# A change to a kernel

A Trainium2 kernel in raw Bass. Each change is traced through the code before it is run; then its result is given, and at the end why.

## The inputs

From the reference program:

~~~python
D_MODEL = 1024
BATCH = 1
SEQ = 256
DEPTH = 2
DEC_BATCH = 1
DEC_SEQ = 32
PAST_LEN = 512
CHUNK = 64
MIX_WIDTH = D_MODEL
C_CONV = MIX_WIDTH // 2
CONV_WIDTH = 31
N_HEADS = 8
HEAD_DIM = (MIX_WIDTH - C_CONV) // N_HEADS
ATT_WIDTH = N_HEADS * HEAD_DIM
N_IDX_HEADS = 8
IDX_DIM = 64
MAX_TOPK = 256
Q_BLOCK = 128
D_FF = 2816
ROPE_THETA = 10000.0
EPS = 1e-6
ATT_SCALE = HEAD_DIM ** -0.5
IDX_SCALE = IDX_DIM ** -0.5
IDX_HEAD_SCALE = N_IDX_HEADS ** -0.5
IN_COLS = 2 * C_CONV + 3 * ATT_WIDTH + N_IDX_HEADS * IDX_DIM + IDX_DIM + N_IDX_HEADS
kernel_name = 'hymba_conformer_dsa_stream_step'
_drawn_inputs = setup_inputs
def setup_inputs(seed: int = 0) -> dict:
    key = jax.random.key(seed)
    ks = jax.random.split(key, 24)
    f32 = jnp.float32
    def nrm(k, shape, scale):
        return jax.random.normal(k, shape, f32) * scale
    def gain(k, shape):
        return 1.0 + 0.02 * jax.random.normal(k, shape, f32)
    return {
        'x_prompt': nrm(ks[0], (BATCH, SEQ, D_MODEL), 1.0),
        'x_sample': nrm(ks[1], (DEC_BATCH, DEC_SEQ, D_MODEL), 1.0),
        'cache_k': nrm(ks[2], (DEPTH, DEC_BATCH, PAST_LEN, N_HEADS, HEAD_DIM), 1.0),
        'cache_v': nrm(ks[3], (DEPTH, DEC_BATCH, PAST_LEN, N_HEADS, HEAD_DIM), 1.0),
        'cache_kidx': nrm(ks[4], (DEPTH, DEC_BATCH, PAST_LEN, IDX_DIM), 1.0),
        'state_conv': nrm(ks[5], (DEPTH, DEC_BATCH, CONV_WIDTH - 1, C_CONV), 0.5),
        'ffn1_norm_pre': gain(ks[6], (DEPTH, D_MODEL)),
        'ffn1_norm_post': gain(ks[7], (DEPTH, D_MODEL)),
        'ffn1_w_up': nrm(ks[8], (DEPTH, D_MODEL, 2 * D_FF), D_MODEL ** -0.5),
        'ffn1_w_down': nrm(ks[9], (DEPTH, D_FF, D_MODEL), D_FF ** -0.5),
        'mix_norm_pre': gain(ks[10], (DEPTH, D_MODEL)),
        'mix_norm_post': gain(ks[11], (DEPTH, D_MODEL)),
        'w_in': nrm(ks[12], (DEPTH, D_MODEL, IN_COLS), D_MODEL ** -0.5),
        'conv_w': nrm(ks[13], (DEPTH, CONV_WIDTH, C_CONV), CONV_WIDTH ** -0.5),
        'conv_b': nrm(ks[14], (DEPTH, C_CONV), 0.02),
        'conv_ln_g': gain(ks[15], (DEPTH, C_CONV)),
        'conv_ln_b': nrm(ks[16], (DEPTH, C_CONV), 0.02),
        'w_out': nrm(ks[17], (DEPTH, MIX_WIDTH, D_MODEL), MIX_WIDTH ** -0.5),
        'ffn2_norm_pre': gain(ks[18], (DEPTH, D_MODEL)),
        'ffn2_norm_post': gain(ks[19], (DEPTH, D_MODEL)),
        'ffn2_w_up': nrm(ks[20], (DEPTH, D_MODEL, 2 * D_FF), D_MODEL ** -0.5),
        'ffn2_w_down': nrm(ks[21], (DEPTH, D_FF, D_MODEL), D_FF ** -0.5),
    }
def setup_inputs(seed=0):
    import zlib
    import numpy as np
    out = dict(_drawn_inputs(seed))
    spreads = {}
    factors = {'ffn2_norm_pre': 3.009, 'ffn2_norm_post': 3.907}
    for name, (base, spread) in spreads.items():
        noise = np.random.default_rng([zlib.crc32(name.encode()), seed]).standard_normal(out[name].shape)
        drawn = base * np.exp(spread * noise) if base else spread * noise
        out[name] = __import__('jax').numpy.asarray(drawn.astype(out[name].dtype))
    for name, factor in factors.items():
        out[name] = (out[name] * factor).astype(out[name].dtype)
    return out
~~~

## The kernel

This version passes the check below. Parts that the changes do not touch are left out, as marked.

~~~python
from contextlib import ExitStack
import numpy as np
import concourse.bass as bass
from concourse import mybir
F32 = mybir.dt.float32
F32R = mybir.dt.float32r
ALU = mybir.AluOpType
ACT = mybir.ActivationFunctionType
P = 128
D = 1024
SEQ = 256
DEC = 32
T = SEQ + DEC
PAST = 512
SKEYS = PAST + DEC
DEPTH = 2
DFF = 2816
KD = D // P
KF = DFF // P
CC = 512
CT = CC // P
TAPS = 31
HIST = TAPS - 1
HEADS = 8
HD = 64
CHUNK = 64
THETA = 10000.0
TOPK_P = min(256, SEQ // 4)
TOPK_S = min(256, SKEYS // 4)
EPS = 1e-6
STRIP = 256
NEG = -1.0e30
BARRED = -1.0e38
TAKEN = -3.0e38
# ... lines 35 to 40 stand in the diff
EXT = HIST + SEQ + HIST + DEC
CO = EXT - HIST
SAMPLE_AT = SEQ + HIST
U_UP, U_DOWN, U_IN, U_OUT = 4 * UP_STEPS, 24, 24, 8
U_LAYER = 2 * (U_UP + U_DOWN) + U_IN + U_OUT
QUAD = P // 4
TQ = (TAPS + 3) // 4
GROUPS = CC // QUAD
SPAN = CO + 4 * (TQ - 1)
SPAN0 = (0, P, T - P)
KEEP_BUSY = 6
MERGED = 5
# ... lines 53 to 55 left out
QI, A, G, Q, K, V = 0, 4, 8, 12, 16, 20
def ffn_unit(f):
    return (f // 2) * U_LAYER + (f % 2) * (U_UP + U_DOWN + U_IN + U_OUT)
def mix_unit(m):
    return m * U_LAYER + U_UP + U_DOWN
def gain(n, l, c):
    return (n * DEPTH + l) * KD + c
def cvec(n, l, ct):
    return 6 * DEPTH * KD + (n * DEPTH + l) * CT + ct
def build(nc, ins, consts, outs):
    (y_prompt, y_sample, prompt_k, prompt_v, prompt_ki, prompt_conv,
     sample_k, sample_v, sample_ki, sample_conv) = outs
    with ExitStack() as ctx:
# ... lines 69 to 71 left out
        at = [0]
        def sb(name, shape, dt=F32):
            size = int(np.prod(shape[1:])) * 4
            t = nc.alloc_sbuf_tensor_at(name, list(shape), dt, offset=BASE + at[0])
            at[0] += (size + 31) // 32 * 32
            assert at[0] <= SIZE - 64, (name, at[0])
            return t
        def sem(name):
            return ctx.enter_context(nc.semaphore(name))
        raw = sb("raw", [P, 2, 8, STRIP])
        whi = sb("whi", [P, 4, 8, P], F32R)
        wlo = sb("wlo", [P, 4, 8, P], F32R)
        x = sb("x", [P, KD, T])
        hh = sb("hh", [P, KD, T], F32R)
        hl = sb("hl", [P, KD, T], F32R)
# ... lines 87 to 103 left out
        proj_at = at[0]
        proj = sb("proj", [P, 24 * T])
        ident = sb("ident", [P, P])
        ones = sb("ones", [P, P])
# ... lines 108 to 110 left out
        par = sb("par", [P, 120])
        tap4 = sb("tap4", [P, DEPTH * GROUPS * TQ])
# ... lines 113 to 129 left out
        at[0] = g_at
# ... lines 131 to 139 left out
        at[0] = kc_at
# ... lines 141 to 146 left out
        at[0] = g_at
        sqx = sb("sqx", [P, KD, T])
        at[0] = rel_at
        prob = sb("prob", [P, 2, SKEYS])
        at[0] = ropa_at
        probP = sb("probP", [P, 4, 384])
        assert at[0] <= kc_at
        at[0] = g_at
        pairT = sb("pairT", [P, 4, 384])
        assert at[0] <= rel_at
        at[0] = proj_at
        krow = sb("krow", [P, 3, CC])
        crow = sb("crow", [HIST, 2, CC])
        assert at[0] <= proj_at + Q * T * 4
        at[0] = proj_at + QI * T * 4
        rep.append(sb("rep1", [P, 4, 2, SPAN]))
        assert at[0] <= proj_at + Q * T * 4
        at[0] = proj_at + Q * T * 4
        kidx = sb("kidx", [P, 4, 2 * HD])
        wtail = sb("wtail", [P, KD, WIDX])
# ... lines 167 to 172 stand in the diff
        assert at[0] <= proj_at + 24 * T * 4
        at[0] = shared_a
        probT = sb("probT", [P, 2, 640])
# ... lines 176 to 183 stand in the diff
        def bank(b, rows=slice(0, P), lo=0, n=T):
            return ps[rows, 512 * b + lo:512 * b + lo + n]
        const_in = sem("const_in")
        ident_in = sem("ident_in")
# ... lines 188 to 193 stand in the diff
        x_T = sem("x_T")
        loaded = [sem("loaded0"), sem("loaded1")]
        hi_ready = sem("hi_ready")
        lo_ready = sem("lo_ready")
        w_used = sem("w_used")
        x_ready = sem("x_ready")
        sq_ready = sem("sq_ready")
# ... lines 201 to 205 left out
        hh_ready = sem("hh_ready")
        hl_ready = sem("hl_ready")
# ... lines 208 to 241 left out
        lg_done = sem("lg_done")
        rel_ready = sem("rel_ready")
        rel_used = sem("rel_used")
        glu_r = sem("glu_r")
        sig_ready = sem("sig_ready")
        u_ready = sem("u_ready")
        st_T = sem("st_T")
# ... lines 249 to 255 stand in the diff
        yc_saved = sem("yc_saved")
        mu_done = sem("mu_done")
        dev_ready = sem("dev_ready")
        csq_ready = sem("csq_ready")
        csq_used = sem("csq_used")
        croot_ready = sem("croot_ready")
        cn_ready = sem("cn_ready")
# ... lines 263 to 286 left out
        ms_ready = sem("ms_ready")
        w_of = {0: ("ffn1_w_up", "ffn1_w_down"), 1: ("ffn2_w_up", "ffn2_w_down")}
        def strip_view(w, l, r0, rows, c0):
            return ins[w][l, r0:r0 + rows, :].rearrange("(k p) n -> p k n", p=P)[:, :, bass.ds(c0, STRIP)]
        block = ctx.enter_context(nc.Block())
        @block.sync
        def _(sp):
            def load(q, wait, src, n=8):
                sp.wait_ge(lo_ready, wait)
                sp.dma_start(raw[:, q, 0:n, :], src).then_inc(loaded[q], 16)
# ... lines 297 to 301 left out
            def down_step(f, i):
                w = w_of[f % 2][1]
                u = ffn_unit(f) + U_UP
                for r in range(6):
                    d, part = divmod(r, 3)
                    load(r % 2, u + 12 * i + 2 * r - 2,
                         strip_view(w, f // 2, part * 8 * P, PARTS[part] * P, (2 * i + d) * STRIP), PARTS[part])
            def in_step(m, i, c0):
                u = mix_unit(m)
                load(0, u + 4 * i - 2, strip_view("w_in", m, 0, D, c0))
                load(1, u + 4 * i, strip_view("w_in", m, 0, D, c0 + STRIP))
            def replicate(b):
                for j in range(4):
# ... lines 315 to 327 stand in the diff
                    m = f // 2
                    up_step(f, 1)
                    sp.wait_ge(crow_ready, 2 * m + 2)
                    sp.wait_ge(krow_ready, 3 * m + 3)
                    sp.dma_start(prompt_conv[m, 0], crow[:, 0, :]).then_inc(late_out, 16)
                    sp.dma_start(sample_conv[m, 0], crow[:, 1, :]).then_inc(late_out, 16)
                    sp.dma_start(prompt_k[m, 0].rearrange("(j p) h d -> p j (h d)", p=P), krow[:, 0:2, :]).then_inc(late_out, 16)
                    sp.dma_start(sample_k[m, 0].rearrange("p h d -> p (h d)"), krow[0:DEC, 2, :]).then_inc(late_out, 16)
                with sp.Fori(2 if f % 2 else 1, UP_STEPS) as i:
                    up_step(f, i)
                if f % 2 == 0:
                    m = f // 2
                    kix = ins["cache_kidx"][m, 0].rearrange("(j p) d -> p j d", p=P)
                    w_tail = ins["w_in"][m].rearrange("(k p) n -> p k n", p=P)[:, :, KI_COL:KI_COL + WIDX]
                    sp.wait_ge(lo_ready, ffn_unit(f) + U_UP - 2)
                    sp.dma_start(wtail[:], w_tail).then_inc(tail_in, 16)
                    sp.dma_start(kidx[:, :, 0:HD], kix).then_inc(kidx_in, 16)
                    sp.dma_start(kidx[:, :, HD:2 * HD], kix).then_inc(kidx_in, 16)
                    sp.dma_start(statein[:], ins["state_conv"][m, 0]).then_inc(state_in, 16)
                with sp.Fori(0, 2) as i:
                    down_step(f, i)
                if f % 2 == 0:
                    in_step(m, 0, QI_COL)
                    in_step(m, 1, 0)
                    sp.wait_ge(x_ready, 8 * (3 * m + 1) + 1)
                    sp.dma_start(kc[:], ins["cache_k"][m, 0].rearrange("(j p) h d -> p j (h d)", p=P)).then_inc(kc_in, 16)
                    sp.dma_start(vc[:], ins["cache_v"][m, 0].rearrange("(j p) h d -> p j (h d)", p=P)).then_inc(vc_in, 16)
                    with sp.Fori(2, 5) as i:
                        in_step(m, i, (i - 1) * 2 * STRIP)
                    sp.wait_ge(u_ready, 4 * m + 4)
                    sp.wait_ge(st_ready, m + 1)
                    sp.wait_ge(kcT_done, 4 * m + 4)
# ... lines 360 to 366 left out
                    sp.wait_ge(vrow_ready, 3 * m + 3)
                    sp.wait_ge(kirow_ready, m + 1)
                    sp.dma_start(prompt_v[m, 0].rearrange("(j p) h d -> p j (h d)", p=P), vrow[:, 0:2, :]).then_inc(rows_out, 16)
                    sp.dma_start(sample_v[m, 0].rearrange("p h d -> p (h d)"), vrow[0:DEC, 2, :]).then_inc(rows_out, 16)
                    sp.dma_start(prompt_ki[m, 0].rearrange("(j p) d -> p j d", p=P), kirow[:, 0:2, :]).then_inc(rows_out, 16)
                    sp.dma_start(sample_ki[m, 0], kirow[0:DEC, 2, :]).then_inc(rows_out, 16)
            for half in range(2):
                cols = slice(half * 512, (half + 1) * 512)
                for tt, (t0, n) in enumerate(TOK):
                    sp.wait_ge(yrow_ready, 3 * half + tt + 1)
                    dst = y_prompt[0, t0:t0 + n, cols] if tt < 2 else y_sample[0, :, cols]
                    sp.dma_start(dst, xrow[0:n, tt, cols]).then_inc(y_out, 16)
            sp.wait_ge(y_out, 16 * 6)
            sp.wait_ge(rows_out, 16 * 4 * DEPTH)
            sp.wait_ge(late_out, 16 * 4 * DEPTH)
        @block.scalar
        def _(act):
# ... lines 384 to 388 left out
            def split_hi(unit, raw_slot, split_slot, half, raw_count, n=8, old=True):
                act.wait_ge(loaded[raw_slot], 16 * raw_count)
                if old:
                    act.wait_ge(w_used, unit - 3)
                act.activation(whi[:, split_slot, 0:n, :], raw[:, raw_slot, 0:n, half * P:(half + 1) * P],
                               ACT.Copy).then_inc(hi_ready, 1)
            def split_quad(u0, i, rel, down_raw=None, old=True):
                q, half = divmod(rel, 2)
                split_hi(u0 + 4 * i + rel, q, rel, half, u0 // 4 + i + 1, 8, old)
            def split_x(s, hq, g, between=None):
                for c in range(KD):
                    if between is not None:
                        between(c)
                    act.wait_ge(x_ready, 8 * s + c + 1)
                    act.activation(hh[:, c, :], x[:, c, :], ACT.Copy, scale=par[:, g + c:g + c + 1]).then_inc(hh_ready, 1)
                    act.activation(sqx[:, c, :], x[:, c, :], ACT.Square).then_inc(sq_ready, 1)
            def pre_root(s):
                act.wait_ge(sx_done, s + 1)
                act.activation(root[:], bank(6), ACT.Sqrt, bias=epsc[:, 0:1], scale=1.0 / D).then_inc(root_ready, 1)
            def post_root(s, half_step):
                k = 4.0 if half_step else 1.0
                act.wait_ge(ss_done, s + 1)
                act.activation(rcol[:], ps[:].rearrange("p (b n) -> p b n", b=8)[:, 5:8, 0], ACT.Sqrt,
                               bias=epsc[:, 1:2] if half_step else epsc[:, 0:1], scale=k / D).then_inc(root_ready, 1)
            def save_y(s, c, b, slot, unit):
                act.wait_ge(w_used, unit + 1)
                act.wait_ge(acc_ready, 9 * s + c + 1)
                act.activation(ysq[:, slot * T:(slot + 1) * T], bank(b), ACT.Square).then_inc(ysq_ready, 1)
                act.activation(y[:, bass.ds(c * T, T)], bank(b), ACT.Copy).then_inc(y_saved, 1)
            def sqrt_table():
                link(act.activation(stat[:, 80:81], epsc[:, 0:1], ACT.Sqrt))
            def ffn(f, s):
                u = ffn_unit(f)
                def up_step(i, first):
                    if first:
                        split_quad(u + 4, i, 0)
                        split_quad(u + 4, i, 1)
                        pre_root(s)
                    for j in range(2):
# ... lines 428 to 430 left out
                        if not first:
                            split_quad(u + 4, i, j)
                    for j in range(2):
                        split_quad(u + 4, i, 2 + j)
                        act.wait_ge(gt_ready, KF * f + 2 * i + j + 1)
                        act.activation(ghi[:, bass.ds((2 * i + j) * T, T)], gt[:, j * T:(j + 1) * T],
                                       ACT.Copy).then_inc(ghi_ready, 1)
# ... lines 438 to 443 stand in the diff
                    jj = j + 4
                    if jj < 12:
                        r, half = divmod(jj, 2)
                        split_hi(ud + 12 * i + jj, r % 2, jj % 4, half, ud // 4 + 3 * i + r // 2 + 1, PARTS[r % 3])
                    elif not last:
                        r, half = divmod(jj - 12, 2)
                        split_hi(ud + 12 * i + jj, r % 2, jj % 4, half, ud // 4 + 3 * i + 3 + r // 2 + 1, 8)
# ... lines 451 to 457 left out
                if f % 2 == 0:
                    act.wait_ge(tail_in, 16 * (f // 2 + 1))
                    act.activation(wthi[:], wtail[:], ACT.Copy).then_inc(tail_hi, 1)
                down_step(1, f == 2 * DEPTH - 1)
                post_root(s, True)
            def save_rows(m, c):
                if c in (1, 2):
                    tt = c - 1
                    act.wait_ge(krow_T, 3 * m + tt + 1)
                    act.activation(krow[:, tt, :], bank(tt, n=CC), ACT.Copy).then_inc(krow_ready, 1)
                if c == 3:
                    act.wait_ge(krow_T, 3 * m + 3)
                    act.activation(krow[0:DEC, 2, :], bank(2, slice(64, 64 + DEC), n=CC), ACT.Copy).then_inc(krow_ready, 1)
                if c in (4, 5):
                    g = c - 4
                    act.wait_ge(crow_T, 2 * m + g + 1)
                    act.activation(crow[:, g, :], bank(2, slice(32 * g, 32 * g + HIST), n=CC), ACT.Copy).then_inc(crow_ready, 1)
            def save_cached(m, c):
# ... lines 476 to 478 left out
                act.activation(kiTs[:, 0:PAST], bank(7, n=PAST), ACT.Copy).then_inc(kiTs_ready, 1)
            def mixer(m, s):
                u = mix_unit(m)
                def save_proj(k, n):
                    act.wait_ge(w_used, u + k + 1)
                    act.activation(proj[:, k * T:(k + 1) * T], bank(PROJ_BANK[k // 4] + k % 4),
                                   ACT.Copy).then_inc(proj_saved, 1)
# ... lines 486 to 490 left out
                act.activation(wiT[HD:WIDX, :], bank(4, slice(HD, WIDX)), ACT.Copy).then_inc(tail_saved, 1)
# ... lines 492 to 497 left out
                act.activation(kiTs[:, PAST:SKEYS], kiT[:, SEQ:T], ACT.Copy).then_inc(kiTs_ready, 1)
                save_proj(A, 0)
                split_next(A)
                for g in range(2):
                    act.wait_ge(lgS_done, 2 * m + g + 1)
                    act.activation(relS[:, g, :], bank(4 + 2 * g, n=SKEYS), ACT.Relu,
                                   scale=(HD * HEADS) ** -0.5).then_inc(relS_ready, 1)
                for h in range(HEADS):
                    b = INDEX_BANKS[h % 4]
                    act.wait_ge(lg_done, 8 * m + h + 1)
                    act.activation(bank(b, n=384), bank(b, n=384), ACT.Relu,
                                   scale=(HD * HEADS) ** -0.5).then_inc(rel_ready, 1)
# ... lines 510 to 571 left out
                def save_att(hp):
                    act.wait_ge(pv_done, 10 * m + (3, 6, 8, 10)[hp])
                    act.activation(y[:, (4 + hp) * T:(4 + hp) * T + SEQ], bank(2 + hp % 2, n=SEQ),
                                   ACT.Copy).then_inc(att_saved, 1)
                    act.wait_ge(att_saved, 5 * m + 2 + hp)
                    act.activation(hh[:, 4 + hp, :], y[:, (4 + hp) * T:(5 + hp) * T], ACT.Copy).then_inc(hh_ready, 1)
# ... lines 578 to 622 left out
                act.activation(cinv[:], bank(7), ACT.Sqrt, bias=epsc[:, 0:1], scale=1.0 / CC).then_inc(croot_ready, 1)
                link(act.activation(stat[:, 80:81], epsc[:, 0:1], ACT.Silu))
                save_att(3)
                for ct in range(CT):
                    act.wait_ge(cn_ready, 4 * m + ct + 1)
                    link(act.activation(y[:, ct * T:(ct + 1) * T], y[:, ct * T:(ct + 1) * T], ACT.Silu,
                                        bias=par[:, cvec(2, m, ct):cvec(2, m, ct) + 1],
                                        scale=par[:, cvec(1, m, ct):cvec(1, m, ct) + 1]))
                    act.activation(hh[:, ct, :], y[:, ct * T:(ct + 1) * T], ACT.Copy).then_inc(hh_ready, 1)
                sqrt_table()
                uo = u + U_IN
                for i in range(2):
                    for j in range(4):
                        if i == 0:
                            split_quad(uo + 4, i, j)
                        save_y(s, 4 * i + j, j if i else 4 + j, j % 2, uo + 4 * i + j)
                        if i:
# ... lines 640 to 665 stand in the diff
                ffn(2 * l, 3 * l)
                split_x(3 * l + 1, 4 * l + 1, gain(2, l, 0), between=lambda c: save_cached(l, c))
                mixer(l, 3 * l + 1)
                split_x(3 * l + 2, 4 * l + 3, gain(4, l, 0), between=lambda c: save_rows(l, c))
                act.wait_ge(rows_out, 16 * 4 * (l + 1))
                ffn(2 * l + 1, 3 * l + 2)
            for n in range(6):
                half, tt = divmod(n, 3)
                act.wait_ge(yT_done, n + 1)
                k = TOK[tt][1]
                act.activation(xrow[0:k, tt, half * 512:(half + 1) * 512], bank(n, slice(0, k), n=512),
                               ACT.Copy).then_inc(yrow_ready, 1)
        @block.vector
        def _(dve):
# ... lines 680 to 684 left out
            def split_lo(unit, raw_slot, split_slot, half, n=8):
                dve.wait_ge(hi_ready, unit + 1)
                cols = slice(half * P, (half + 1) * P)
                dve.tensor_tensor(wlo[:, split_slot, 0:n, :], raw[:, raw_slot, 0:n, cols],
                                  whi[:, split_slot, 0:n, :].bitcast(F32), ALU.subtract).then_inc(lo_ready, 1)
            def split_quad(u0, i, rel):
                q, half = divmod(rel, 2)
                split_lo(u0 + 4 * i + rel, q, rel, half)
            def low_x(hq, g, c):
                dve.wait_ge(hh_ready, 8 * hq + c + 1)
                dve.scalar_tensor_tensor(out=hl[:, c, :], in0=x[:, c, :], scalar=par[:, g + c:g + c + 1],
                                         in1=hh[:, c, :].bitcast(F32), op0=ALU.mult, op1=ALU.subtract).then_inc(hl_ready, 1)
# ... lines 697 to 712 left out
            def split_last(u, half):
                if half == 0:
                    dve.wait_ge(hi_ready, u + 4)
                k = slice(4 * half, 4 * half + 4)
                dve.tensor_tensor(wlo[:, 3, k, :], raw[:, 1, k, P:2 * P], whi[:, 3, k, :].bitcast(F32),
                                  ALU.subtract).then_inc(lo_ready if half else last_lo, 1)
            def residual(s, g, hq_next, g_next, last=None):
# ... lines 720 to 726 left out
                def gained(c):
                    if c >= 2:
                        dve.wait_ge(x_ready, 8 * (s + 1) + c - 1)
                    dve.scalar_tensor_tensor(out=upd[:, (c % 2) * T:(c % 2 + 1) * T], in0=y[:, c * T:(c + 1) * T],
                                             scalar=par[:, g + c:g + c + 1], in1=bank(6, lo=8),
                                             op0=ALU.mult, op1=ALU.mult).then_inc(dve_chain, 1)
# ... lines 733 to 756 left out
            def ffn(f, s, g, hq_next, g_next):
# ... lines 758 to 792 left out
                def down_step(i, last):
                    for d in range(2):
                        for j in range(6):
# ... lines 796 to 799 left out
                            r, half = divmod(jj % 12, 2)
# ... lines 801 to 811 left out
            def mixer(m, s, g, hq_next, g_next):
# ... lines 813 to 956 left out
                def low_mix(k, c):
                    dve.wait_ge(hh_ready, 8 * (4 * m + 2) + k + 1)
                    dve.tensor_tensor(hl[:, c, :], y[:, c * T:(c + 1) * T], hh[:, c, :].bitcast(F32),
                                      ALU.subtract).then_inc(hl_ready, 1)
# ... lines 961 to 971 left out
                for tt, (t0, n) in enumerate(TOK):
                    dve.wait_ge(vrow_T, 3 * m + tt + 1)
                    dve.tensor_scalar(vrow[0:n, tt, :], bank(1 + tt, slice(0, n), n=CC), rtok[0:n, tt:tt + 1], None,
                                      ALU.mult).then_inc(vrow_ready, 1)
# ... lines 976 to 993 left out
                for ct in range(CT):
                    yc = y[:, ct * T:(ct + 1) * T]
                    dve.scalar_tensor_tensor(out=yc, in0=bank(5), scalar=-1.0 / CC, in1=yc,
                                             op0=ALU.mult, op1=ALU.add).then_inc(dev_ready, 1)
# ... lines 998 to 1003 left out
                for ct in range(CT):
                    yc = y[:, ct * T:(ct + 1) * T]
                    dve.tensor_tensor(yc, yc, cinv[:], ALU.mult).then_inc(cn_ready, 1)
                low_mix(3, 7)
                for ct in range(CT):
                    low_mix(4 + ct, ct)
                clear_acc(s)
                for rel in range(4):
                    split_quad(u + U_IN + 4, 0, rel)
                    add_sq(s, rel, rel % 2)
                for rel in range(4):
                    split_quad(u + U_IN + 4, 1, rel)
                    if rel < 3:
                        add_sq(s, 4 + rel, rel % 2)
                residual(s, g, hq_next, g_next)
            dve.memset(ones[:], 1.0)
            dve.memset(epsc[:, 0:1], EPS)
# ... lines 1021 to 1035 stand in the diff
                following = (4 * l + 4, gain(0, l + 1, 0)) if l < DEPTH - 1 else (None, None)
                ffn(2 * l + 1, 3 * l + 2, gain(5, l, 0), *following)
        @block.gpsimd
        def _(pool):
            def split_lo(unit, raw_slot, split_slot, half):
                pool.wait_ge(hi_ready, unit + 1)
                cols = slice(half * P, (half + 1) * P)
                pool.tensor_tensor(wlo[:, split_slot, :, :], raw[:, raw_slot, :, cols],
                                   whi[:, split_slot, :, :].bitcast(F32), ALU.subtract).then_inc(lo_ready, 1)
# ... lines 1045 to 1057 stand in the diff
                if 4 * m + ct >= 2:
                    pool.wait_ge(conv_done, 4 * m + ct - 1)
                n = (m * CT + ct) * 4 * TQ
                eye = stack[:].rearrange("p (o c) -> p o c", o=1).to_broadcast([P, 4 * TQ, QUAD])
                tap = tap4[:, n:n + 4 * TQ].rearrange("p (n o) -> p n o", o=1).to_broadcast([P, 4 * TQ, QUAD])
                pool.tensor_tensor(wconv[:, ct % 2, :, :], eye, tap, ALU.mult).then_inc(wconv_ready, 1)
# ... lines 1064 to 1070 stand in the diff
                pool.wait_ge(lo_ready, u + 4)
                step(u + 4, 0)
                pool.wait_ge(r_ready, 3 * m + 2)
                if m:
                    pool.wait_ge(rope_done, 13 * m)
                pool.tensor_tensor(cosR[:], cosT[:], rinv[:], ALU.mult).then_inc(cos_ready, 1)
                pool.tensor_tensor(sinR[:], sinT[:], rinv[:], ALU.mult).then_inc(cos_ready, 1)
                with pool.Fori(1, 6) as i:
# ... lines 1079 to 1082 left out
        def _(pe):
            def triple(out, slot, k, hi, lo, start, stop):
                pe.matmul(out, wlo[:, slot, k, :], hi, start=start, stop=False)
                pe.matmul(out, whi[:, slot, k, :], lo, start=False, stop=False)
                return pe.matmul(out, whi[:, slot, k, :], hi, start=False, stop=stop)
            def sum_squares(s):
                pe.wait_ge(accx_ready, s + 1)
                pe.matmul(bank(6), ones[:], accx[:], start=True, stop=True).then_inc(sx_done, 1)
# ... lines 1091 to 1132 left out
            def first_step(u0, hq, banks, order=range(KD), s=None, m=None, halves=None, merged=MERGED):
                if halves is None:
                    pe.wait_ge(lo_ready, u0 + 4)
                else:
                    pe.wait_ge(lo_ready, u0 + 3)
                    pe.wait_ge(last_lo, halves)
                if m is not None:
                    pe.wait_ge(tail_lo, m + 1)
                for n, k in enumerate(order[:merged]):
                    if halves is not None and n == 4:
                        pe.wait_ge(lo_ready, u0 + 4)
                    pe.wait_ge(hh_ready, 8 * hq + n + 1)
                    for rel in range(4):
                        pe.matmul(bank(banks[rel]), wlo[:, rel, k, :], hh[:, k, :], start=(n == 0), stop=False)
                        pe.matmul(bank(banks[rel]), whi[:, rel, k, :], hh[:, k, :], start=False, stop=False)
                    pe.wait_ge(hl_ready, 8 * hq + n + 1)
                    for rel in range(4):
                        pe.matmul(bank(banks[rel]), whi[:, rel, k, :], hl[:, k, :], start=False, stop=False)
                    if m is not None:
                        tail(k)
                if m is not None:
                    for k in range(merged, KD):
                        pe.wait_ge(hl_ready, 8 * hq + k + 1)
                        last = tail(k)
                    last.then_inc(tail_done, 1)
                for rel in range(4):
                    for n, k in enumerate(order[merged:], merged):
                        if rel == 0:
                            pe.wait_ge(hl_ready, 8 * hq + n + 1)
                        last = triple(bank(banks[rel]), rel, k, hh[:, k, :], hl[:, k, :], False, n == KD - 1)
                    last.then_inc(w_used, 1)
                    if rel == (3 if m is None else 2) and s is not None:
                        sum_squares(s)
            def up_step(f, i, second=False):
                u = ffn_unit(f)
                for rel in range(4):
                    if second and f % 2 and rel < 3:
                        if rel < 2:
                            pe.wait_ge(krow_ready, 3 * (f // 2) + rel + 1)
                        else:
                            pe.wait_ge(crow_ready, 2 * (f // 2) + 2)
                    pe.wait_ge(lo_ready, u + 4 * i + rel + 1)
                    if rel == 3 or not second:
                        pe.wait_ge(gr_ready if rel < 2 else up_ready, KF * f + 2 * i + rel % 2 - 1)
                    for k in range(KD):
                        last = triple(bank(rel), rel, k, hh[:, k, :], hl[:, k, :], k == 0, k == KD - 1)
                    last.then_inc(w_used, 1)
            def down_step(f, s, i, first):
                ud = ffn_unit(f) + U_UP
                for d in range(2):
                    for part in range(3):
                        for col in range(2):
                            j = 6 * d + 2 * part + col
                            pe.wait_ge(lo_ready, ud + 12 * i + j + 1)
                            if part == 0:
                                if first:
                                    pe.wait_ge(gr_ready if d == 0 else up_ready, KF * f + KF)
                                else:
                                    pe.wait_ge(y_saved, 8 * s + 4 * i + 2 * d + col - 3)
                            if first and d == 0 and col == 0:
                                pe.wait_ge(glo_ready, KF * f + 8 * part + PARTS[part])
                            for k in range(PARTS[part]):
                                kk = 8 * part + k
# ... lines 1196 to 1206 stand in the diff
            def mixer(m, s, hq):
                u = mix_unit(m)
                def in_part(j, b, ks):
                    for k in ks:
                        last = triple(bank(b), j % 4, k, hh[:, k, :], hl[:, k, :], k == 0, k == KD - 1)
                    if ks[-1] == KD - 1:
                        last.then_inc(w_used, 1)
                def in_unit(j, b):
                    pe.wait_ge(lo_ready, u + j + 1)
                    in_part(j, b, range(KD))
# ... lines 1217 to 1475 left out
                pe.wait_ge(dev_ready, 4 * m + 4)
                pe.wait_ge(croot_ready, m + 1)
                uo = u + U_IN
                first_step(uo, 4 * m + 2, (4, 5, 6, 7), (4, 5, 6, 7, 0, 1, 2, 3))
                for rel in range(4):
                    pe.wait_ge(lo_ready, uo + 4 + rel + 1)
                    for k in range(KD):
# ... lines 1483 to 1507 stand in the diff
                ffn(2 * l + 1, 3 * l + 2, 4 * l + 3)
            for n in range(6):
                half, tt = divmod(n, 3)
                pe.wait_ge(x_ready, 8 * 6 + 4 * (half + 1))
                t0, k = TOK[tt]
                for c in range(4):
                    last = pe.transpose(bank(n, slice(0, k), c * P, P), x[:, 4 * half + c, t0:t0 + k], ident[:])
                last.then_inc(yT_done, 1)
_INS = ["x_prompt", "x_sample", "cache_k", "cache_v", "cache_kidx", "state_conv", "ffn1_norm_pre",
        "ffn1_norm_post", "ffn1_w_up", "ffn1_w_down", "mix_norm_pre", "mix_norm_post", "w_in", "conv_w", "conv_b",
        "conv_ln_g", "conv_ln_b", "w_out", "ffn2_norm_pre", "ffn2_norm_post", "ffn2_w_up", "ffn2_w_down"]
_OUTS = [(1, SEQ, D), (1, DEC, D), (DEPTH, 1, SEQ, HEADS, HD), (DEPTH, 1, SEQ, HEADS, HD), (DEPTH, 1, SEQ, HD),
         (DEPTH, 1, HIST, CC), (DEPTH, 1, DEC, HEADS, HD), (DEPTH, 1, DEC, HEADS, HD), (DEPTH, 1, DEC, HD),
         (DEPTH, 1, HIST, CC)]
def shape_constants():
# ... lines 1523 to 1526 left out
    half = np.arange(P) % (HD // 2)
# ... lines 1528 to 1533 left out
    return {"ident": np.eye(P, dtype=f), "swap": swap, "stack": np.tile(np.eye(DEC, dtype=f), (4, 1)),
            "cosT": np.ascontiguousarray(np.cos(angle).astype(f)[:, half].T),
            "sinT": np.ascontiguousarray(np.sin(angle).astype(f)[:, half].T)}
def kernel(**inputs):
# ... lines 1538 to 1540 left out
    arrays, ins, consts = {}, {}, {}
    for name in _INS:
        a = np.ascontiguousarray(inputs[name])
        arrays[f"in_{name}"] = a
        ins[name] = nc.dram_tensor(f"in_{name}", a.shape, mybir.dt.from_np(a.dtype), kind="ExternalInput").ap()
    for name, a in shape_constants().items():
        arrays[f"const_{name}"] = a
        consts[name] = nc.dram_tensor(f"const_{name}", a.shape, F32, kind="ExternalInput").ap()
# ... lines 1549 to 1552 left out
~~~

## The check

Each version is built for the chip and then run in the instruction-level simulator with its race detector on. The run must end, and the outputs must be finite and agree with the reference within bounds. A version can fail by a data race, a semaphore race, a deadlock, NaN or inf, wrong values, a read of memory that it has not written, or a refusal by the build. The simulator fills memory that was never written with NaN and refuses most reads of bytes that still belong to an earlier tile.

## Change 1, to the kernel above

~~~diff
--- before.py
+++ after.py
@@ -35,6 +35,9 @@
 assert TOPK_P % 8 == 0 and TOPK_S % 8 == 0
 TOK = [(0, 128), (128, 128), (256, 32)]
 UP_STEPS = DFF // STRIP
+HEAD_BANK = (0, 1, 2, 6)
+LOW_SPLIT = 3
+WARM_UP = 10
 QI_COL = 5 * CC
 KI_COL = QI_COL + CC
 WIDX = HD + HEADS
@@ -167,6 +170,8 @@
         assert at[0] <= proj_at + K * T * 4
         at[0] = proj_at + K * T * 4
         kiTs = sb("kiTs", [P, SKEYS])
+        taprow = sb("taprow", [P, DEPTH, P])
+        assert at[0] <= proj_at + V * T * 4
         at[0] = proj_at + V * T * 4
         wthi = sb("wthi", [P, KD, WIDX], F32R)
         wtlo = sb("wtlo", [P, KD, WIDX], F32R)
@@ -176,8 +181,9 @@
         assert at[0] <= g_at
         at[0] = g_at
         xrow = sb("xrow", [P, 3, D])
+        gain0 = sb("gain0", [KD, P])
+        par0 = sb("par0", [P, KD])
         prow = sb("prow", [120, P])
-        trow = sb("trow", [TQ, DEPTH, GROUPS, 4, QUAD])
         sqx0 = sb("sqx0", [P, KD, T])
         assert at[0] <= g_end
         ps = ctx.enter_context(nc.psum_tensor("ps", [P, 8 * 512], F32))
@@ -188,6 +194,11 @@
         taps_in = sem("taps_in")
         taps_T = sem("taps_T")
         x_in = sem("x_in")
+        xcol_in = [sem(f"xcol_in{b}") for b in range(4)]
+        gate0_in = sem("gate0_in")
+        up0_in = sem("up0_in")
+        gain0_in = sem("gain0_in")
+        head_lo = sem("head_lo")
         par_in = sem("par_in")
         par_T = sem("par_T")
         par_ready = sem("par_ready")
@@ -249,7 +260,7 @@
         st_ready = sem("st_ready")
         crow_T = sem("crow_T")
         crow_ready = sem("crow_ready")
-        trow_zero = sem("trow_zero")
+        taprow_zero = sem("taprow_zero")
         rep_in = [sem("rep_in0"), sem("rep_in1")]
         wconv_ready = sem("wconv_ready")
         conv_done = sem("conv_done")
@@ -315,13 +326,36 @@
                     for g in range(4):
                         sp.dma_start(rep[b][QUAD * j:QUAD * (j + 1), g, :, :],
                                      ext[QUAD * g:QUAD * (g + 1), 2 * b:2 * b + 2, j:j + SPAN]).then_inc(rep_in[b], 16)
+            def x_block(b):
+                cols = slice(2 * b * P, 2 * (b + 1) * P)
+                sp.dma_start(xrow[:, 0:2, cols],
+                             ins["x_prompt"][0, :, cols].rearrange("(j p) d -> p j d", p=P)).then_inc(xcol_in[b], 16)
+            def first_unit(rel, signal):
+                q, half = divmod(rel, 2)
+                w = ins["ffn1_w_up"][0].rearrange("(k p) n -> p k n", p=P)
+                sp.dma_start(raw[:, q, :, half * P:(half + 1) * P],
+                             w[:, :, bass.ds(q * DFF + half * P, P)]).then_inc(signal, 16)
             for f in range(2 * DEPTH):
                 if f == 0:
-                    sp.dma_start(xrow[:, 0:2, :], ins["x_prompt"][0].rearrange("(j p) d -> p j d", p=P)).then_inc(x_in, 16)
+                    x_block(0)
                     sp.dma_start(xrow[0:DEC, 2, :], ins["x_sample"][0]).then_inc(x_in, 16)
-                    sp.wait_ge(ident_in, 16)
-                    sp.dma_start(raw[:, 0], strip_view("ffn1_w_up", 0, 0, D, 0)).then_inc(loaded[0], 16)
-                    sp.dma_start(raw[:, 1], strip_view("ffn1_w_up", 0, 0, D, DFF)).then_inc(loaded[1], 16)
+                    first_unit(0, gate0_in)
+                    x_block(1)
+                    first_unit(1, loaded[0])
+                    x_block(2)
+                    x_block(3)
+                    first_unit(2, up0_in)
+                    first_unit(3, loaded[1])
+                    for n, name in enumerate(("ffn1_norm_pre", "ffn1_norm_post", "mix_norm_pre", "mix_norm_post",
+                                              "ffn2_norm_pre", "ffn2_norm_post")):
+                        r = gain(n, 0, 0)
+                        sp.dma_start(prow[r:r + DEPTH * KD, :],
+                                     ins[name].rearrange("l (c p) -> (l c) p", p=P)).then_inc(par_in, 16)
+                    for n, name in enumerate(("conv_b", "conv_ln_g", "conv_ln_b")):
+                        r = cvec(n, 0, 0)
+                        sp.dma_start(prow[r:r + DEPTH * CT, :],
+                                     ins[name].rearrange("l (c p) -> (l c) p", p=P)).then_inc(par_in, 16)
+                    sp.wait_ge(head_lo, 4)
                 else:
                     up_step(f, 0)
                 if f % 2:
@@ -438,6 +472,9 @@
                 up_step(0, True)
                 with act.Fori(1, UP_STEPS) as i:
                     up_step(i, False)
+                if f == 0:
+                    act.wait_ge(taps_T, 1)
+                    act.activation(tap4[:], bank(5, n=DEPTH * GROUPS * TQ), ACT.Copy).then_inc(par_ready, 1)
                 sqrt_table()
                 ud = u + U_UP
                 def ahead(i, j, last):
@@ -640,26 +677,33 @@
                             split_quad(uo + 4, i, j)
                 post_root(s, False)
             act.dma_start(ident[:], consts["ident"]).then_inc(ident_in, 16)
-            for n, name in enumerate(("ffn1_norm_pre", "ffn1_norm_post", "mix_norm_pre", "mix_norm_post",
-                                      "ffn2_norm_pre", "ffn2_norm_post")):
-                r = gain(n, 0, 0)
-                act.dma_start(prow[r:r + DEPTH * KD, :], ins[name].rearrange("l (c p) -> (l c) p", p=P)).then_inc(par_in, 16)
-            for n, name in enumerate(("conv_b", "conv_ln_g", "conv_ln_b")):
-                r = cvec(n, 0, 0)
-                act.dma_start(prow[r:r + DEPTH * CT, :], ins[name].rearrange("l (c p) -> (l c) p", p=P)).then_inc(par_in, 16)
+            act.dma_start(gain0[:], ins["ffn1_norm_pre"][0].rearrange("(c p) -> c p", p=P)).then_inc(gain0_in, 16)
+            def head_hh(c):
+                act.wait_ge(x_T, c + 1)
+                act.activation(hh[:, c, :], bank(HEAD_BANK[c % 4]), ACT.Copy, scale=par0[:, c:c + 1]).then_inc(hh_ready, 1)
+            def head_hi(rel, landed):
+                q, half = divmod(rel, 2)
+                act.wait_ge(landed, 16)
+                act.activation(whi[:, rel, :, :], raw[:, q, :, half * P:(half + 1) * P], ACT.Copy).then_inc(hi_ready, 1)
             act.wait_ge(par_T, 1)
-            act.activation(par[:], bank(6, n=120), ACT.Copy).then_inc(par_ready, 1)
+            act.activation(par0[:], bank(3, n=KD), ACT.Copy).then_inc(par_ready, 1)
             act.wait_ge(par_ready, 1)
-            for c in range(KD):
-                act.wait_ge(x_ready, c + 1)
-                act.activation(hh[:, c, :], x[:, c, :], ACT.Copy, scale=par[:, c:c + 1]).then_inc(hh_ready, 1)
-            act.wait_ge(ms_ready, 1)
-            for rel in range(4):
-                split_quad(0, 0, rel, old=False)
+            head_hh(0)
+            head_hi(0, gate0_in)
+            head_hh(1)
+            head_hi(1, loaded[0])
+            for c in range(2, 5):
+                head_hh(c)
+            head_hi(2, up0_in)
+            for c in range(5, KD):
+                head_hh(c)
+            head_hi(3, loaded[1])
+            act.wait_ge(par_T, 2)
+            act.activation(par[:], bank(7, n=120), ACT.Copy).then_inc(par_ready, 1)
+            act.wait_ge(par_ready, 2)
+            act.wait_ge(x_ready, KD)
             for c in range(KD):
                 act.activation(sqx0[:, c, :], x[:, c, :], ACT.Square).then_inc(sq_ready, 1)
-            act.wait_ge(taps_T, 1)
-            act.activation(tap4[:], bank(1, n=DEPTH * GROUPS * TQ), ACT.Copy).then_inc(par_ready, 1)
             for l in range(DEPTH):
                 if l:
                     split_x(3 * l, 4 * l, gain(0, l, 0))
@@ -1021,15 +1065,27 @@
             dve.memset(epsc[:, 1:2], 4.0 * EPS)
             dve.memset(ext[:, :, EXT:EXT + 1], 0.0)
             dve.memset(ext[:, :, 0:HIST], 0.0).then_inc(ms_ready, 1)
+            def head_copy(c):
+                dve.wait_ge(x_T, c + 1)
+                dve.tensor_copy(x[:, c, :], bank(HEAD_BANK[c % 4])).then_inc(x_ready, 1)
+            def head_hl(c):
+                dve.wait_ge(hh_ready, c + 1)
+                dve.wait_ge(x_ready, c + 1)
+                dve.scalar_tensor_tensor(out=hl[:, c, :], in0=x[:, c, :], scalar=par0[:, c:c + 1],
+                                         in1=hh[:, c, :].bitcast(F32), op0=ALU.mult, op1=ALU.subtract).then_inc(hl_ready, 1)
+            def head_low(rel):
+                dve.wait_ge(hi_ready, rel + 1)
+                q, half = divmod(rel, 2)
+                dve.tensor_tensor(wlo[:, rel, 0:LOW_SPLIT, :], raw[:, q, 0:LOW_SPLIT, half * P:(half + 1) * P],
+                                  whi[:, rel, 0:LOW_SPLIT, :].bitcast(F32), ALU.subtract).then_inc(lo_ready, 1)
             for c in range(KD):
-                dve.wait_ge(x_T, c + 1)
-                dve.tensor_copy(x[:, c, :], bank(c % 4)).then_inc(x_ready, 1)
-            dve.wait_ge(par_ready, 1)
-            dve.wait_ge(x_ready, KD)
-            for c in range(KD):
-                low_x(0, gain(0, 0, 0), c)
-            for rel in range(4):
-                split_quad(0, 0, rel)
+                head_copy(c)
+                if c:
+                    head_hl(c - 1)
+                if c in (1, 2, 5, 7):
+                    head_low((1, 2, 5, 7).index(c))
+            head_hl(KD - 1)
+            dve.wait_ge(par_ready, 2)
             for l in range(DEPTH):
                 ffn(2 * l, 3 * l, gain(1, l, 0), 4 * l + 1, gain(2, l, 0))
                 mixer(l, 3 * l + 1, gain(3, l, 0), 4 * l + 3, gain(4, l, 0))
@@ -1045,13 +1101,19 @@
             def step(u0, i):
                 for rel in range(4):
                     split_lo(u0 + 4 * i + rel, rel // 2, rel, rel % 2)
-            pool.memset(trow[:], 0.0).then_inc(trow_zero, 1)
-            pool.wait_ge(trow_zero, 1)
+            for rel in range(4):
+                pool.wait_ge(hi_ready, rel + 1)
+                q, half = divmod(rel, 2)
+                pool.tensor_tensor(wlo[:, rel, LOW_SPLIT:KD, :], raw[:, q, LOW_SPLIT:KD, half * P:(half + 1) * P],
+                                   whi[:, rel, LOW_SPLIT:KD, :].bitcast(F32), ALU.subtract).then_inc(head_lo, 1)
+            pool.memset(taprow[:], 0.0).then_inc(taprow_zero, 1)
+            pool.wait_ge(taprow_zero, 1)
             for l in range(DEPTH):
-                for j in range(4):
-                    n = len(range(j, TAPS, 4))
-                    pool.dma_start(trow[0:n, l, :, j, :],
-                                   ins["conv_w"][l, j:TAPS:4, :].rearrange("k (g c) -> k g c", c=QUAD)).then_inc(taps_in, 16)
+                for q in range(TQ):
+                    n = min(4, TAPS - 4 * q)
+                    pool.dma_start(taprow[q:P:TQ, l, 0:n * QUAD].rearrange("g (j c) -> g j c", c=QUAD),
+                                   ins["conv_w"][l, 4 * q:4 * q + n, :].rearrange("j (g c) -> g j c",
+                                                                                  c=QUAD)).then_inc(taps_in, 16)
             for name, dst in (("swap", swap), ("cosT", cosT), ("sinT", sinT), ("stack", stack)):
                 pool.dma_start(dst[:], consts[name]).then_inc(const_in, 16)
             def conv_weights(m, ct):
@@ -1064,7 +1126,7 @@
             for m in range(DEPTH):
                 u = mix_unit(m)
                 if m == 0:
-                    pool.wait_ge(par_ready, 2)
+                    pool.wait_ge(par_ready, 3)
                     pool.wait_ge(const_in, 16 * 4)
                 conv_weights(m, 0)
                 conv_weights(m, 1)
@@ -1196,11 +1258,57 @@
                                 last = triple(bank(2 * d + col), j % 4, k, ghi[:, kk * T:(kk + 1) * T],
                                               glo[:, kk * T:(kk + 1) * T], kk == 0, kk == KF - 1)
                             last.then_inc(w_used, 1)
+            def x_chunk(c):
+                if c % 2 == 0:
+                    pe.wait_ge(xcol_in[c // 2], 16)
+                if c >= 4:
+                    pe.wait_ge(x_ready, c - 3)
+                    pe.wait_ge(hh_ready, c - 3)
+                for tt, (t0, n) in enumerate(TOK):
+                    last = pe.transpose(bank(HEAD_BANK[c % 4], lo=t0, n=n), xrow[0:n, tt, c * P:(c + 1) * P], ident[0:n, 0:n])
+                last.then_inc(x_T, 1)
+            def head_step():
+                banks = (4, 5, 7, 3)
+                for k in range(KD):
+                    pe.wait_ge(hh_ready, k + 1)
+                    for rel in range(2):
+                        if k == 0:
+                            pe.wait_ge(lo_ready, rel + 1)
+                        if k == LOW_SPLIT:
+                            pe.wait_ge(head_lo, rel + 1)
+                        pe.matmul(bank(banks[rel]), wlo[:, rel, k, :], hh[:, k, :], start=(k == 0), stop=False)
+                        pe.matmul(bank(banks[rel]), whi[:, rel, k, :], hh[:, k, :], start=False, stop=False)
+                    if k + 4 < KD:
+                        x_chunk(k + 4)
+                    pe.wait_ge(hl_ready, k + 1)
+                    for rel in range(2):
+                        last = pe.matmul(bank(banks[rel]), whi[:, rel, k, :], hl[:, k, :], start=False, stop=(k == KD - 1))
+                        if k == KD - 1:
+                            last.then_inc(w_used, 1)
+                pe.wait_ge(par_in, 16 * 9)
+                pe.transpose(bank(7, n=120), prow[:], ident[0:120, 0:120]).then_inc(par_T, 1)
+                pe.wait_ge(par_ready, 2)
+                for rel in range(2, 4):
+                    pe.wait_ge(lo_ready, rel + 1)
+                    for k in range(KD):
+                        if k == LOW_SPLIT:
+                            pe.wait_ge(head_lo, rel + 1)
+                        last = triple(bank(banks[rel]), rel, k, hh[:, k, :], hl[:, k, :], k == 0, k == KD - 1)
+                    last.then_inc(w_used, 1)
+                sum_squares(0)
             def ffn(f, s, hq):
-                first_step(ffn_unit(f), hq, (4, 5, 7, 3), s=s, halves=3 * f // 2 - 1 if f and f % 2 == 0 else None, merged=6)
+                if f == 0:
+                    head_step()
+                else:
+                    first_step(ffn_unit(f), hq, (4, 5, 7, 3), s=s, halves=3 * f // 2 - 1 if f % 2 == 0 else None, merged=6)
                 up_step(f, 1, second=True)
                 with pe.Fori(2, UP_STEPS) as i:
                     up_step(f, i)
+                if f == 0:
+                    pe.wait_ge(taps_in, 16 * TQ * DEPTH)
+                    for l in range(DEPTH):
+                        last = pe.transpose(bank(5, lo=l * P, n=P), taprow[:, l, :], ident[:])
+                    last.then_inc(taps_T, 1)
                 down_step(f, s, 0, True)
                 down_step(f, s, 1, False)
                 sum_y(s, None if f % 2 else f // 2)
@@ -1483,25 +1591,15 @@
                         last = triple(bank(rel), rel, k, hh[:, k, :], hl[:, k, :], k == 0, k == KD - 1)
                     last.then_inc(w_used, 1)
                 sum_y(s, rows=m)
+            pe.wait_ge(ms_ready, 1)
+            for _ in range(WARM_UP):
+                pe.matmul(bank(6, n=P), ones[:], ones[:], start=True, stop=True)
             pe.wait_ge(ident_in, 16)
-            pe.wait_ge(x_in, 32)
-            for c in range(KD):
-                if c >= 4:
-                    pe.wait_ge(x_ready, c - 3)
-                for tt, (t0, n) in enumerate(TOK):
-                    last = pe.transpose(bank(c % 4, lo=t0, n=n), xrow[0:n, tt, c * P:(c + 1) * P], ident[0:n, 0:n])
-                last.then_inc(x_T, 1)
-            pe.wait_ge(par_in, 16 * 9)
-            pe.transpose(bank(6, n=120), prow[:], ident[0:120, 0:120]).then_inc(par_T, 1)
-            pe.wait_ge(taps_in, 16 * 4 * DEPTH)
-            pe.wait_ge(x_ready, 6)
-            for n in range(DEPTH * GROUPS):
-                last = pe.transpose(bank(1, lo=TQ * n, n=TQ),
-                                    trow[:, n // GROUPS, n % GROUPS].rearrange("k j c -> k (j c)"), ident[0:TQ, 0:TQ])
-            last.then_inc(taps_T, 1)
-            pe.wait_ge(ms_ready, 1)
-            pe.wait_ge(par_ready, 1)
-            pe.wait_ge(x_ready, KD)
+            pe.wait_ge(gain0_in, 16)
+            pe.transpose(bank(3, n=KD), gain0[:], ident[0:KD, 0:KD]).then_inc(par_T, 1)
+            pe.wait_ge(x_in, 16)
+            for c in range(4):
+                x_chunk(c)
             for l in range(DEPTH):
                 ffn(2 * l, 3 * l, 4 * l)
                 mixer(l, 3 * l + 1, 4 * l + 1)
~~~

### Trace

1. Hunks in diff order.
- Constants HEAD_BANK (0,1,2,6), LOW_SPLIT 3, WARM_UP 10.
- `taprow` [128,2,128] joins the K part of proj.
- `trow` leaves the g region, `gain0` and `par0` enter it, and `sqx0` moves.
- Semaphores: xcol_in[4], gate0_in, up0_in, gain0_in, head_lo, taprow_zero.
- SP: x in four column blocks, four weight units, then the nine prow DMAs.
- ACT: the tap4 copy moves after the up loop and reads bank 5. The head is rewritten.
- DVE: head copies, hl and low parts interleaved.
- Pool: wlo k 3..7, and tap DMAs in a new layout. Its par_ready wait goes from 2 to 3.
- PE: x_chunk, head_step, warm-up, and tap transposes in bank 5.

2. Space. kiTs takes 544*4 = 2176 B and taprow 1024 B, so 3200 B against the 4608 B between K and V. In the g region trow (16384 B) goes and 544 B come. sqx0 now starts at 12288+512+32+512 = 13344 B, and the region shrinks. Both fit.

3. Can ffn(0) overwrite the moved sqx0, or xrow, before they are read? `ghi` writes wait on `gt_ready`. The normalisation root comes from `pre_root`, which waits for `sx_done`, which PE raises after `accx_ready`, the sum of the squares. The hidden DVE lines form gt. If gt uses the root, as the printed pre_root placement implies, all sqx0 reads precede any ghi write. xrow and par0 readers finish before PE's head ends. Nothing printed breaks this.

4. x DMAs. x_block(b) writes columns 256b..256b+255, one signal of 16 each. x_chunk waits at even c, and odd c follows it. x_in now has one DMA and PE waits for 16. Block 3 covers c=6,7. Correct.

5. Weight DMAs. first_unit(0..3) fill raw[q] halves at columns q*DFF+half*128, the same bytes as the old strips. loaded[0] and loaded[1] each get 16, so the next `raw_count` of 2 (32) still fits. Refill of raw[0] waits for `head_lo` 4 and then lo_ready 2; raw[1] waits for lo_ready 4. Those cover pool and DVE reads, and hi_ready precedes both. No early overwrite.

6. Are both parts of wlo there when PE reads? k=0 waits lo_ready rel+1 (DVE, k 0..2), and k=3 waits head_lo rel+1 (pool, k 3..7). The same holds for rel 2,3. ACT's rewrite of whi slot 0 for unit 4 needs w_used 1, raised after PE waited head_lo 1, so pool has finished reading whi. DVE's rewrite of wlo follows hi_ready 5. w_used receives 4 increments, as the old first_step gave.

7. Deadlock in the head? ACT order is hh0, hi0, hh1, hi1, hh2-4, hi2, hh5-7, hi3. DVE order is copy0; copy1, hl0, low0; copy2, hl1, low1; copy3, hl2; copy4, hl3; copy5, hl4, low2; copy6, hl5; copy7, hl6, low3; hl7. PE gives chunks 0-3 freely.
- k=0 needs lo_ready 2: copy2 (x_T 3), hh 2, hi 2, all available. Then chunk 4 needs x_ready 1 and hh 1.
- k=3 needs hl 4, hence copy4, hence x_T 5, raised at k=0. Chunk 7 is raised here.
- k=5 needs hh 6 after hi2, which needs only a DMA. DVE low2 needs hi 3.
- k=7 needs hl 8 after low3, which needs hi 4, after hh 8 (x_T 8 from k=3).
No cycle.

8. PE then waits par_in 144. SP issues those nine DMAs before its `head_lo` wait. par_T 2 lets ACT copy par, after hi3, giving par_ready 2. DVE waits for that before ffn. PE waits for it before bank 7 is reused by rel 2.

9. PSUM banks. Chunk c≥4 reuses the bank of c-4 after both `x_ready` and `hh_ready` reach c-3, so both readers are covered. Warm-up and chunk 3 share bank 6 on PE alone. Bank 3 held gain0; ACT read it before any hh. sum_squares writes bank 6 after hh 8 and hl 8, and hl 8 implies x_ready 8. up_step(0,1) reuses banks 0-2 after the same waits. No write overlaps a reader.

10. Two readers: `head_hh(c)` on ACT and `head_copy(c)` on DVE both wait only `x_T` c+1 and read the same bank. Could that count as a conflict? The Trainium skill's PSUM page says ScalarE and VectorE reads of one bank and quadrant at once collide on hardware, reads included. Nothing orders this pair, and at c=0 both may start together. Neither writes, so no byte can differ in value by order. Whether the simulator's race detector reports read against read is not shown; it remains an open risk.

11. hl: head_hl reads x (x_ready c+1), hh (hh_ready c+1) and par0, which ACT wrote before hh. The gain rows in par0 come from `ffn1_norm_pre`[0] as (c p), transposed to [128,8]; column c is the chunk gain, equal to par[:, c].

12. Removed ms_ready on ACT: epsc is first read in pre_root, after sx_done, and PE waited ms_ready before its warm-up. ones is covered likewise.

13. Tap layout. taprow row 8g+q holds w[4q+j, 32g+c] at column 32j+c. Its transpose gives row 32j+c, column 128l+8g+q. conv_weights reads n = (m*CT+ct)*32, i.e. (16m+4ct)*8, the same order. For q=7, n=3 leaves the fourth tap at the memset zero; the DMAs wait `taprow_zero`. DMAs: 8*2*16 = 256, which is PE's wait `16 * TQ * DEPTH`.

14. Bank 5 for the taps. It held gate unit 1 of step 0. Later up_step waits on gr_ready and up_ready come after that step's consumption. ACT's copy waits `taps_T`, and PE raises it after its loop, which needs from ACT only what ACT issues before that copy.

15. Counts of par_ready: par0 1, par 2, tap4 3. Pool waits 3 before reading tap4, and stack is covered by const_in 64. That wait blocks nobody in ffn(0), because Pool's head_lo work and its tap DMAs precede it.

16. Weighing. Values, counts and waits close. The riskiest new access is the chunk bank reuse, closed by `pe.wait_ge(hh_ready, c - 3)` next to the x_ready wait. The residue is the unordered ACT/DVE read pair of step 10, which could be reported as a bank conflict. The forecast is a pass, with that as the leading alternative.

Verdict before the run: it passes the check (chance of passing: 71 in 100).

### Result

The version failed with a data race.

~~~text
PsumBankConflict: PSUM bank conflict (core 0): Activation READ(ps) and the earlier DVE READ(ps) both use PSUM bank 0, partitions 0-31, and nothing orders them: the earlier instruction is DVE instruction #6 and engine Activation is only synchronized with DVE instructions through #5.
Prior Instruction I-2329 : DVE TensorCopy wait:S[x_T]>=1 out=[dt.float32@x_52_set:[[2304, 128], [1, 288]]] in=[dt.float32@ps_set:[[4096, 128], [1, 288]]]  update:S[x_ready]++1
Current Instruction I-751 : ACT Activation wait:S[x_T]>=1 out=[dt.float32r@hh_53_set:[[2304, 128], [1, 288]]] in=[dt.float32@ps_set:[[4096, 128], [1, 288]], 0, dt.float32@par0_119_set:[[8, 128], [1, 1]], 0] func=ActivationFunctionType.Copy  update:S[hh_ready]++1
~~~

## Trying a fix

Step 10 found this pair. Prior I-2329 is the DVE `head_copy(0)` and current I-751 the ACT `head_hh(0)`; both wait only `x_T` >= 1 and read bank 0. The bank conflict check reports read against read, so ACT must stop reading the bank or be ordered.

~~~diff
--- before.py
+++ after.py
@@ -680,6 +680,6 @@
             act.dma_start(gain0[:], ins["ffn1_norm_pre"][0].rearrange("(c p) -> c p", p=P)).then_inc(gain0_in, 16)
             def head_hh(c):
-                act.wait_ge(x_T, c + 1)
-                act.activation(hh[:, c, :], bank(HEAD_BANK[c % 4]), ACT.Copy, scale=par0[:, c:c + 1]).then_inc(hh_ready, 1)
+                act.wait_ge(x_ready, c + 1)
+                act.activation(hh[:, c, :], x[:, c, :], ACT.Copy, scale=par0[:, c:c + 1]).then_inc(hh_ready, 1)
             def head_hi(rel, landed):
                 q, half = divmod(rel, 2)
~~~

ACT now reads the SBUF copy `x`, so DVE is the only reader of the four chunk banks, and the float32 copy leaves the values alone. New risk: a wait cycle, as `head_hh(c)` needs `head_copy(c)`. Before that copy DVE needs `hh_ready` c-1 at most, and `head_low` 0, 1, 2 need `hi_ready` 1, 2, 3, issued before `head_hh` 1, 2, 5. No cycle follows. A hidden second fault in the taps or left-out lines remains possible. Chance of passing: 84 in 100.

The patched version passed the check.

The run confirms that the check accepts ScalarE reading `x` after the DVE copy; the patched version was not run on a chip. It cures the fault and gives up the overlap of `head_hh(c)` with `head_copy(c)` and the direct PSUM read. "DVE is the only reader of the four chunk banks" holds for the chunks alone: `pre_root` later reads `bank(6)` on ACT. The check reported no further fault.

## Why change 1 failed

The rule that decides the case is on the Trainium skill's PSUM page: two different engines may not access one bank and quadrant at once, reads against reads included. Before the change, the head waited for `x_ready` and read `x[:, c, :]`, so only DVE read the chunks from PSUM. On a chip, reads that overlap would raise `PSUM_COLLISION`, status 1004, and mostly return wrong data.

The trace in hindsight. Step 10 found the exact pair and the rule, then left the pair as an open risk. It wrote "Neither writes, so no byte can differ in value by order". That treats the hazard as one of byte order only. The PSUM page it had just cited says colliding readers mostly get wrong data, so equal bytes in the bank protect nothing.

It was right that nothing printed before the run shows whether read against read is reported; the result shows that it is. Step 16 then ranked the bank reuse above this pair. The waits it relied on order PE's write after the readers, never the readers with each other, and the pair needed a change before the run, not a place as the leading alternative.

The removed lines in the ACT hunk were the sign: they dropped the wait on `x_ready` and the read of `x[:, c, :]`.

The deciding counts recount correctly: 13344 B for `sqx0` in step 2, 256 for `taps_in` in step 13, and 3 for `par_ready` in step 15. The reuse claim of step 9 holds for PE's writes against the readers.

To carry over. When a change lets two engines access the same PSUM bank and quadrant, for example by reading the bank directly instead of its SBUF copy, check that something orders the two accesses, even if both only read.
